# A change to a kernel

A Trainium2 kernel in Tile for eight cores. Each change is traced through the code before it is run; then its result is given, and at the end why.

## The inputs

From the reference program:

~~~python
D_MODEL = 1024
BATCH = 1
SEQ = 256
DEPTH = 2
HEAD_DIM = 64
BLK = 128
H_SB = 4
DIL_PATTERNS = ((128, 1), (512, 4), (2048, 16))
H_PER_DIL = 2
H_DIL = H_PER_DIL * len(DIL_PATTERNS)
H_SWA_Q = 6
H_SWA_KV = 2
SWA_WINDOW = 128
N_BUCKETS = 32
MAX_REL_DIST = 2048
N_SOFT_HEADS = H_DIL + H_SWA_Q
D_FF = 2816
RMS_EPS = 1e-6
ADA_CHUNKS = 9
IN_SPLITS = (H_SB * HEAD_DIM, H_SB * HEAD_DIM, H_SB * HEAD_DIM,
             H_DIL * HEAD_DIM, H_DIL * HEAD_DIM, H_DIL * HEAD_DIM,
             H_SWA_Q * HEAD_DIM, H_SWA_KV * HEAD_DIM, H_SWA_KV * HEAD_DIM,
             D_MODEL, D_MODEL, D_MODEL)
D_IN = sum(IN_SPLITS)
kernel_name = 'hybrid_sb_dilated_swa_macaron'
_drawn_inputs = setup_float32
def setup_float32(seed: int = 0) -> dict:
    key = jax.random.key(0)
    ks = jax.random.split(key, 18)
    f32 = jnp.float32
    nrm = lambda k, shape, scale: jax.random.normal(k, shape, f32) * scale
    return {
        'x': nrm(ks[0], (BATCH, SEQ, D_MODEL), 1.0),
        'c': nrm(ks[1], (BATCH, D_MODEL), 1.0),
        'w_ada': nrm(ks[2], (DEPTH, D_MODEL, ADA_CHUNKS * D_MODEL), 0.5 * D_MODEL ** -0.5),
        'b_ada': nrm(ks[3], (DEPTH, ADA_CHUNKS * D_MODEL), 0.02),
        'norm_gain': 1.0 + nrm(ks[4], (DEPTH, 3, D_MODEL), 0.05),
        'w_ffn_gate': nrm(ks[5], (DEPTH, 2, D_MODEL, D_FF), D_MODEL ** -0.5),
        'w_ffn_up': nrm(ks[6], (DEPTH, 2, D_MODEL, D_FF), D_MODEL ** -0.5),
        'w_ffn_down': nrm(ks[7], (DEPTH, 2, D_FF, D_MODEL), D_FF ** -0.5),
        'w_in': nrm(ks[8], (DEPTH, D_MODEL, D_IN), D_MODEL ** -0.5),
        'w_br_sb': nrm(ks[9], (DEPTH, H_SB * HEAD_DIM, D_MODEL), (H_SB * HEAD_DIM) ** -0.5),
        'w_br_dil': nrm(ks[10], (DEPTH, H_PER_DIL * HEAD_DIM, D_MODEL), (H_PER_DIL * HEAD_DIM) ** -0.5),
        'w_br_swa': nrm(ks[11], (DEPTH, H_SWA_Q * HEAD_DIM, D_MODEL), (H_SWA_Q * HEAD_DIM) ** -0.5),
        'w_out': nrm(ks[12], (DEPTH, D_MODEL, D_MODEL), D_MODEL ** -0.5),
        'sinks': nrm(ks[13], (DEPTH, H_SWA_Q), 0.5),
        'rel_bias': nrm(ks[14], (N_BUCKETS, N_SOFT_HEADS), 0.5),
        'final_gain': 1.0 + nrm(ks[15], (D_MODEL,), 0.05),
    }
def setup_float32(seed=0):
    import zlib
    import numpy as np
    out = dict(_drawn_inputs(seed))
    spreads = {}
    factors = {'norm_gain': 2.844, 'sinks': 8.0}
    for name, (base, spread) in spreads.items():
        noise = np.random.default_rng([zlib.crc32(name.encode()), seed]).standard_normal(out[name].shape)
        drawn = base * np.exp(spread * noise) if base else spread * noise
        out[name] = __import__('jax').numpy.asarray(drawn.astype(out[name].dtype))
    for name, factor in factors.items():
        out[name] = (out[name] * factor).astype(out[name].dtype)
    return out
def setup_inputs():
    return {k: jnp.asarray(v).astype(jnp.bfloat16) for k, v in setup_float32(0).items()}
~~~

## The kernel

This version passes the check below. Lines that stand in the diff are not repeated here, as marked.

~~~python
import math
import numpy as np
import ml_dtypes
import concourse.bass as bass
from concourse import mybir
BF = mybir.dt.bfloat16
F32 = mybir.dt.float32
I32 = mybir.dt.int32
AF = mybir.ActivationFunctionType
OP = mybir.AluOpType
AX = mybir.AxisListType
G8 = [list(range(8))]
# ... lines 13 to 18 stand in the diff
    return {
        "c": (None, ALLC),
        "w_ada": (None, ALLC, None),
        "w_ffn_gate": (None, None, None, ALLC),
        "w_ffn_up": (None, None, None, ALLC),
        "w_ffn_down": (None, None, ALLC, None),
    }
def _bucket(n):
    n = np.asarray(n)
    nf = np.maximum(n, 1).astype(np.float32)
    large = 16 + (np.log(nf / np.float32(16)) / np.float32(math.log(2048 / 16)) * np.float32(16)).astype(np.int32)
    return np.where(n < 16, n, np.minimum(large, 31))
def _constants():
    bf = ml_dtypes.bfloat16
    oh = np.zeros((8, 33, 4, 384), np.float32)
    flag = np.zeros((8, 128, 8), np.float32)
    for core in range(8):
        dil = core < 2
        for i in range(384):
            rel = 255 - i
            for u, g in enumerate((0, 2, 1)):
                if dil:
                    w, d = ((128, 1), (512, 4), (2048, 16))[g]
                    ok = rel >= 0 and rel % d == 0 and rel <= w
                else:
                    ok = g == 0 and 0 <= rel <= 127
                oh[core, int(_bucket(rel)) if ok else 32, u, i] = 1.0
            if rel < 1:
                oh[core, 32, 3, i] = 1.0
        flag[core, :, 0] = 0.0 if dil else -1.0e30
        flag[core, :, 1] = 1.0 if dil else 0.0
        flag[core, :, 2] = 0.0 if dil else 1.0
        flag[core, :, 3] = NEG if dil else 0.0
        flag[core, 0:64, 4] = 1.0
        flag[core, 64:128, 4] = -0.5
        flag[core, :, 5] = 0.125
        flag[core, :, 6] = 1.0
        flag[core, 0:64, 7] = 0.125
        flag[core, 64:128, 7] = 1.0
    idn = np.eye(128, dtype=np.float32)
    mats = np.stack([idn, idn[::-1]], axis=1).astype(bf)
    return oh.reshape(8, 33, 1536).astype(bf), flag, mats
def _rev(a):
    step, n = a.ap[-1]
    return bass.AP(tensor=a.tensor, offset=a.offset + (n - 1) * step, ap=[*[list(z) for z in a.ap[:-1]], [-step, n]])
def kernel(tc, ins, outs):
    nc = tc.nc
    oh_n, flag_n, mats_n = _constants()
    oh_d = nc.inline_tensor(oh_n, name="c_onehot")
    flag_d = nc.inline_tensor(flag_n, name="c_flag")
    mats_d = nc.inline_tensor(mats_n, name="c_mats")
    toep = nc.dram_tensor("toep", [1536], BF, kind="Internal")
    pid = nc.partition_id()
    sl = (pid + 6) % 8
    nt = sl // 6
    kv = sl // 3
    is7 = sl // 7
    f0 = pid * 128
    V = nc.vector
    S_ = nc.scalar
    flight = []
    def load(out, in_):
        i = nc.sync.dma_start(out=out, in_=in_)
        if len(flight) >= 3:
            tc.add_manual_dep(i.ins, flight[-3].ins.name, DEP, reason="pace")
        flight.append(i)
# ... lines 85 to 93 stand in the diff
        load(ada[0][:, 0:3072], ins["w_ada"][0, :, 0:3072])
        mats = wp.tile([128, 2, 128], BF, name="mats")
        load(mats[:], mats_d[:])
        idn, anti = mats[:, 0, :], mats[:, 1, :]
        bad = wp.tile([72, 2, 128], BF, name="bad")
        load(bad[:], ins["b_ada"].rearrange("l (n p) -> n l p", p=128))
        gn = wp.tile([56, 128], BF, name="gn")
        load(gn[0:48, :], ins["norm_gain"].rearrange("l j (n p) -> (l j n) p", p=128))
        load(gn[48:56, :], ins["final_gain"].rearrange("(n p) -> n p", p=128))
        xo = wp.tile([128, 2, 128], BF, name="xo")
        load(xo[:], ins["x"][0].rearrange("(t p) n -> p t n", p=128)[:, :, bass.ds(f0, 128)])
        wg, wu, wd, win, wb, wo = {}, {}, {}, {}, {}, {}
        def load_gu(l, f):
            wg[l, f] = fp.tile([128, 8, 352], BF, tag="wg", name=f"wg{l}{f}")
            wu[l, f] = fp.tile([128, 8, 352], BF, tag="wu", name=f"wu{l}{f}")
            for w_, s_ in ((wg, "w_ffn_gate"), (wu, "w_ffn_up")):
                src = ins[s_][l, f].rearrange("(k p) n -> p k n", p=128)
                for a in range(2):
                    load(w_[l, f][:, 4 * a:4 * a + 4], src[:, 4 * a:4 * a + 4])
        def load_d(l, f):
            wd[l, f] = fp.tile([128, 3, 1024], BF, tag="wd", name=f"wd{l}{f}")
            load(wd[l, f][:, 0:2, :], ins["w_ffn_down"][l, f, 0:256].rearrange("(k p) n -> p k n", p=128))
            load(wd[l, f][0:96, 2, :], ins["w_ffn_down"][l, f, 256:352])
        def load_attn(l):
            wi = ins["w_in"][l].rearrange("(k p) n -> p k n", p=128)
            w = win[l] = wp.tile([128, 8, 960], BF, name=f"win{l}")
            offs = [
                (0, sl * 64 + 1920 - nt * 1536), (64, sl * 64 + nt * 512),
                (128, kv * 64 + 2304 - nt * 1280 + is7 * 64), (192, sl * 64 + 256 + nt * 640),
                (256, pid * 64 + 1024), (320, pid * 64 + 1408),
                (384, kv * 64 + 2432 - nt * 1024 + is7 * 64), (448, sl * 64 + 512 + nt * 768), (512, pid * 64 + 1792),
            ]
            for d, o in offs:
                load(w[:, :, d:d + 64], wi[:, :, bass.ds(o, 64)])
            for b in range(3):
                load(w[:, :, 576 + 128 * b:704 + 128 * b], wi[:, :, bass.ds(f0 + 2560 + 1024 * b, 128)])
        def load_out(l):
            a = wb[l] = wp.tile([128, 8, 128], BF, name=f"wb{l}")
            cols = bass.ds(f0, 128)
            load(a[0:64, 0:2], ins["w_br_dil"][l].rearrange("(h d) n -> d h n", d=64)[:, :, cols])
            load(a[0:64, 2:8], ins["w_br_swa"][l].rearrange("(h d) n -> d h n", d=64)[:, :, cols])
            load(a[64:128, 2:6], ins["w_br_sb"][l].rearrange("(h d) n -> d h n", d=64)[:, :, cols])
            wo[l] = wp.tile([128, 8, 128], BF, name=f"wo{l}")
            load(wo[l][:], ins["w_out"][l].rearrange("(k p) n -> p k n", p=128)[:, :, cols])
        load_gu(0, 0)
        load_d(0, 0)
        ones_c = wp.tile([128, 1], BF, name="ones_c")
        V.memset(ones_c[:], 1.0)
        ones8 = wp.tile([8, 128], F32, name="ones8")
        V.memset(ones8[:], 1.0)
        halft = wp.tile([128, 256], F32, name="halft")
        V.memset(halft[:], 0.5)
        idf = wp.tile([128, 128], F32, name="idf")
        Fs = [wp.tile([128, 130], F32, name="F0"), wp.tile([128, 258], F32, name="F1")]
        for h in range(2):
            V.memset(Fs[h][:, 128 * (h + 1):128 * (h + 1) + 1], 1.0)
        csf = wp.tile([128, 4], F32, name="csf")
        sc = wp.tile([128, 2], BF, name="sc")
        S_.activation(csf[:, 0:1], cs[:], AF.Tanh, scale=0.5)
        V.tensor_scalar(out=csf[:, 1:2], in0=csf[:, 0:1], scalar1=0.5, scalar2=0.5, op0=OP.mult, op1=OP.add)
        V.tensor_tensor(out=csf[:, 2:3], in0=csf[:, 1:2], in1=cs[:], op=OP.mult)
        V.tensor_copy(out=sc[:, 0:1], in_=csf[:, 2:3])
        V.tensor_tensor(out=csf[:, 3:4], in0=csf[:, 2:3], in1=sc[:, 0:1], op=OP.subtract)
        V.tensor_copy(out=sc[:, 1:2], in_=csf[:, 3:4])
        modf = wp.tile([128, 2, 72], F32, name="modf")
        mown = wp.tile([128, 2, 9], F32, name="mown")
        badT = wp.tile([128, 144], F32, name="badT")
        def mod_send(l, a, b):
            n = b - a
            pm = bank("pm")
            for i, c in enumerate(range(a, b)):
                nc.tensor.matmul(pm[:, 2 * i:2 * i + 2], ada[l][:, c * 128:(c + 1) * 128], sc[:], start=True, stop=True)
            ms = wp.tile([128, n], F32, name=f"ms{l}{a}")
            V.tensor_reduce(ms[:], pm[:, 0:2 * n].rearrange("p (f two) -> p f two", two=2), axis=AX.X, op=OP.add)
            mr = wp.tile([128, 8, n], F32, name=f"mr{l}{a}")
            with tc.collective(replica_groups=G8, shared_outs=[mr[:]], sems=1, stream="M") as cc:
                inc = cc.remote_dma_broadcast_einops(mr[:], ms[:], remote_sem=cc.sems[0], repeat="R p f -> S p R f")
                cc.wait_inc(cc.sems[0], inc, acquire=[mr[:]])
            return mr
        def mod_recv(mr, l, a, b):
            n = b - a
            ma = wp.tile([128, n], F32, name=f"ma{l}{a}")
            V.tensor_reduce(ma[:], mr[:].rearrange("p r f -> p f r"), axis=AX.X, op=OP.add)
            V.tensor_tensor(out=modf[:, l, a:b], in0=ma[:], in1=badT[:, l * 72 + a:l * 72 + b], op=OP.add)
            v = modf[:, l, a:b].rearrange("p (c r) -> p c r", r=8)
            V.tensor_copy(out=mown[:, l, a // 8:b // 8].unsqueeze(2), in_=v[:, :, bass.ds(pid, 1)])
        mr0 = mod_send(0, 0, 24)
        pb = bank("pb", BF)
        for l in range(2):
            nc.tensor.transpose(pb[:, l * 72:(l + 1) * 72], bad[:, l, :], idn[0:72, 0:72])
        nc.tensor.transpose(pb[:, 144:200], gn[:], idn[0:56, 0:56])
        V.tensor_copy(out=badT[:], in_=pb[:, 0:144])
# ... lines 186 to 192 stand in the diff
        for h in range(2):
            nc.tensor.transpose(px[:, h * 128:(h + 1) * 128], xo[:, h, :], idn)
        for h in range(2):
            x0 = hp.tile([128, 128], F32, name="xT")
            V.tensor_copy(out=x0[:], in_=px[:, h * 128:(h + 1) * 128])
            xs.append(x0)
        s1 = wp.tile([128, 6], F32, name="s1")
        m2h = wp.tile([128, 6], F32, name="m2h")
# ... lines 201 to 207 stand in the diff
            sq = hp.tile([128, 128], BF, name="sq")
            S_.activation(sq[:], x[:], AF.Square)
# ... lines 210 to 216 stand in the diff
            pay = hp.tile([128, 130], BF, name="pay")
            V.tensor_copy(out=pay[:, 128:130], in_=mown[:, l, 3 * jj:3 * jj + 1].broadcast_to([128, 2]))
            V.tensor_scalar(out=pay[:, 0:128], in0=x[:], scalar1=s1[:, i:i + 1], scalar2=None, op0=OP.mult)
            sr = sumsq(x, h)
            H = hp.tile([128, 8, 130], BF, name="H")
            ss = hp.tile([8, 128], F32, name="ss")
            with tc.collective(replica_groups=G8, shared_outs=[H[:], ss[:]], sems=2, stream=f"h{h}") as cc:
                i1 = cc.remote_dma_broadcast_einops(H[:], pay[:], remote_sem=cc.sems[0], repeat="R p f -> S p R f")
                i2 = cc.remote_dma_broadcast_einops(ss[:], sr[:], remote_sem=cc.sems[1], repeat="R p f -> S (R p) f")
                cc.wait_inc(cc.sems[0], i1, acquire=[H[:]])
                cc.wait_inc(cc.sems[1], i2, acquire=[ss[:]])
            return H, ss
# ... lines 229 to 247 stand in the diff
        def residual(pz, x, i):
            xn = hp.tile([128, 128], F32, name="xT")
            V.scalar_tensor_tensor(out=xn[:], in0=pz[:, 0:128], scalar=m2h[:, i:i + 1], in1=x[:], op0=OP.mult, op1=OP.add)
            return xn
# ... lines 252 to 259 stand in the diff
            nn = 129 if h == 0 else 128
            pgs = []
            for c, n in enumerate(FCH):
                pg = bank("pg")
                for e, w_ in enumerate((wg[l, f], wu[l, f])):
                    for k in range(8):
                        nc.tensor.matmul(pg[0:n, 256 * e:256 * e + nn], w_[:, k, c * 128:c * 128 + n], H[:, k, 0:nn], start=(k == 0 and e == 0), stop=(k == 7 and e == 1))
                if c == 0:
                    rs = row_scale(rc)
# ... lines 269 to 274 stand in the diff
                    V.tensor_copy(out=bc[0:n, 0:2].unsqueeze(2), in_=pv[:, :, 128:129])
                    V.tensor_scalar(out=bc[0:n, 2:3], in0=pg[0:n, 128:129], scalar1=0.5, scalar2=None, op0=OP.mult)
                    shared[l, f, c] = bc
                bc = shared[l, f, c]
                t12 = ap.tile([128, 2, 128], F32, name="t12")
                V.tensor_tensor(out=t12[0:n], in0=pv[:, :, 0:128], in1=bc3(rs, 2, n), op=OP.mult)
                th = ap.tile([128, 128], F32, name="thf")
                S_.activation(th[0:n], t12[0:n, 0], AF.Tanh, bias=bc[0:n, 2:3], scale=0.5)
                tb = ap.tile([128, 128], F32, name="t1b")
                S_.activation(tb[0:n], t12[0:n, 0], AF.Identity, bias=bc[0:n, 0:1])
                yy = ap.tile([128, 128], F32, name="yy")
# ... lines 286 to 301 stand in the diff
            return residual(pz, x, i)
        flag = wp.tile([128, 8], F32, name="flag")
        rb = wp.tile([33, 4], BF, name="rb")
        oh = wp.tile([33, 1536], BF, name="oh")
        snk = wp.tile([128, 2], BF, name="snk")
        snf = wp.tile([128, 2], F32, name="snf")
        Bt = wp.tile([128, 4, 256], BF, name="Bt")
        def attn_consts():
            load(flag[:], flag_d[bass.ds(pid, 1)].rearrange("o p f -> (o p) f"))
            load(oh[:], oh_d[bass.ds(pid, 1)].rearrange("o p f -> (o p) f"))
            V.memset(rb[:], 0.0)
            V.memset(rb[32:33, :], NEG)
            for g, ho in enumerate(((sl + 6) % 12, pid + 4, pid + 2)):
                load(rb[0:32, g:g + 1], ins["rel_bias"][:, bass.ds(ho, 1)])
            for l in range(2):
                load(snk[:, l:l + 1], ins["sinks"][l:l + 1, bass.ds(sl % 6, 1)].broadcast_to([128, 1]))
            fr = wp.tile([1, 1536], BF, name="fr")
            for g in range(4):
                pf = bank("pf")
                nc.tensor.matmul(pf[0:1, 0:384], rb[:, g:g + 1], oh[:, g * 384:(g + 1) * 384], start=True, stop=True)
                V.tensor_copy(out=fr[:, g * 384:(g + 1) * 384], in_=pf[0:1, 0:384])
            load(toep[:].unsqueeze(0), fr[:])
            load(Bt[:], bass.AP(tensor=toep, offset=0, ap=[[1, 128], [384, 4], [1, 256]]))
            V.tensor_scalar(out=snf[:], in0=snk[:], scalar1=flag[:, 2:3], scalar2=flag[:, 3:4], op0=OP.mult, op1=OP.add)
        m0b = wp.tile([128, 2, 8], BF, name="m0b")
        def v_bias(l):
            V.tensor_copy(out=m0b[:, l, :], in_=modf[:, l, 24:32])
            p = bank("pvb")
            for k in range(8):
                nc.tensor.matmul(p[:, 0:192], m0b[:, l, k:k + 1].broadcast_to([128, 128]), win[l][:, k, 384:576], start=(k == 0), stop=(k == 7))
# ... lines 332 to 339 stand in the diff
            wd_ = 128 * nk
            rc = col_scale(ss)
            pq = bank("pqk")
            for b in range(3):
                for k in range(8):
                    nc.tensor.matmul(pq[:, 129 * b:129 * b + nn], w[:, k, 128 * b:128 * b + 128], H[:, k, 0:nn], start=(k == 0 and b == 0), stop=(k == 7 and b == 2))
            rs = row_scale(rc)
            pqv = pq[:, 0:387].rearrange("p (b f) -> p b f", f=129)
            if h == 0:
                bq = ap.tile([128, 3], F32, name="bq")
                V.tensor_tensor(out=bq[:].unsqueeze(2), in0=pqv[:, :, 128:129], in1=flag[:, 5:8].unsqueeze(2), op=OP.mult)
                shared["bq", l] = bq
                shared["K", l], shared["K2", l], shared["V", l] = [], [], []
            bq = shared["bq", l]
            qk = ap.tile([128, 3, 128], F32, name="qkf")
            V.tensor_tensor(out=qk[:], in0=pqv[:, :, 0:128], in1=bc3(rs, 3), op=OP.mult)
            qkb = hp.tile([128, 3, 128], BF, name="qkb")
            for b in range(3):
                S_.activation(qkb[:, b, :], qk[:, b, :], AF.Identity, bias=bq[:, b:b + 1], scale=flag[:, 5 + b:6 + b])
            pk = bank("pk")
            nc.tensor.matmul(pk[0:64, 0:128], idn[:, 64:128], qkb[:, 2, :], start=True, stop=True)
            k2 = hp.tile([64, 128], BF, name="k2")
# ... lines 362 to 424 stand in the diff
            for g, vs in enumerate((0, 2, 1)):
                for c in range(nk):
                    nc.tensor.matmul(po[0:64, 0:128], Vs[c][:, 64 * vs:64 * vs + 64], PT[:, g, c, :], start=(g == 0 and c == 0), stop=(g == 2 and c == nk - 1))
            oT = ap.tile([128, 128], BF, name="oT")
            V.tensor_scalar(out=oT[:], in0=po[:, 0:128], scalar1=flag[:, 4:5], scalar2=None, op0=OP.mult)
            O = ap.tile([128, 8, 128], BF, name="O")
# ... lines 431 to 445 stand in the diff
            for r in range(2, 6):
                nc.tensor.matmul(pbs[:, 0:128], A[64:128, r, :], O[64:128, r, :], start=(r == 2), stop=(r == 5))
            for b, rr in ((0, (0, 1)), (1, (2, 3, 4, 5, 6, 7))):
                for r in rr:
                    nc.tensor.matmul(pbr[:, b * 128:(b + 1) * 128], A[0:64, r, :], O[0:64, r, :], start=(r == 0), stop=(r == 7))
            prod = ap.tile([128, 3, 128], F32, name="prod")
            V.scalar_tensor_tensor(out=prod[:, 0], in0=tg[:, 0], scalar=1.0, in1=pbs[:, 0:128], op0=OP.add, op1=OP.mult)
            V.scalar_tensor_tensor(out=prod[:, 1:3].rearrange("p b f -> p (b f)"), in0=tg[:, 1:3].rearrange("p b f -> p (b f)"), scalar=1.0, in1=pbr[:, 0:256], op0=OP.add, op1=OP.mult)
            mg = ap.tile([128, 128], BF, name="mg")
            V.tensor_tensor(out=prod[:, 0, :], in0=prod[:, 0, :], in1=prod[:, 1, :], op=OP.add)
            V.tensor_tensor(out=mg[:], in0=prod[:, 0, :], in1=prod[:, 2, :], op=OP.add)
            M = ap.tile([128, 8, 128], BF, name="M")
# ... lines 458 to 509 stand in the diff
            py = bank("py", BF)
            nc.tensor.transpose(py[:, 0:128], y[:], idn)
            yt = hp.tile([128, 128], BF, name="yt")
            V.tensor_copy(out=yt[:], in_=py[:, 0:128])
            Y = hp.tile([128, 8, 128], BF, name="Y")
            ss = hp.tile([8, 128], F32, name="ss")
            with tc.collective(replica_groups=G8, shared_outs=[Y[:], ss[:]], sems=2, stream=f"h{h}") as cc:
                i1 = cc.remote_dma_broadcast_einops(Y[:], yt[:], remote_sem=cc.sems[0], repeat="R p f -> S p R f")
# ... lines 518 to 525 stand in the diff
~~~

## The check

Each version is built for the chip and then run in the instruction-level simulator with its race detector on. The run must end, and the outputs must be finite and agree with the reference within bounds. A version can fail by a data race, a semaphore race, a deadlock, NaN or inf, wrong values, a read of memory that it has not written, or a refusal by the build. The simulator fills memory that was never written with NaN and refuses most reads of bytes that still belong to an earlier tile. Tile gives a tile its slot at its first write; tiles of one tag take their slots in the order in which the code first writes them, while other ready work may be reordered; a deadlock over slots is found when the kernel is built.

## Change 1, to the kernel above

~~~diff
--- before.py
+++ after.py
@@ -13,6 +13,8 @@
 ALLC = ("core_a", "core_b", "hbm")
 NEG = -1.0e9
 EPS = 1e-6
+ET = mybir.EngineType
+ENGS = {ET.PE, ET.DVE, ET.Activation, ET.Pool, ET.SP}
 FCH = (128, 128, 96)
 DEP = mybir.DependencyInfo(mybir.DependencyClass.Sync, mybir.DependencyReason.DATA)
 def input_shard_spec():
@@ -85,9 +87,12 @@
         return i
     with tc.sbuf_pool(name="w", bufs=1) as wp, tc.sbuf_pool(name="f", bufs=2) as fp, \
             tc.sbuf_pool(name="ad", bufs=1) as adp, tc.sbuf_pool(name="a", bufs=2) as ap, \
-            tc.sbuf_pool(name="h", bufs=4) as hp, tc.psum_pool(name="ps", bufs=8) as pp:
+            tc.sbuf_pool(name="h", bufs=4) as hp, tc.psum_pool(name="ps", bufs=6) as pp, \
+            tc.psum_pool(name="pb", bufs=1) as pbig, tc.manual_schedule(engines=ENGS):
         def bank(name, dt=F32):
             return pp.tile([128, 512 if dt == F32 else 1024], dt, tag="bank", name=name)
+        def big(name):
+            return pbig.tile([128, 1024], F32, tag="big", name=name)
         cs = wp.tile([128, 1], BF, name="cs")
         load(cs[:], ins["c"].rearrange("o p -> p o"))
         ada = {0: adp.tile([128, 9216], BF, tag="ada", name="ada0")}
@@ -186,7 +191,7 @@
         gown = wp.tile([128, 7], F32, name="gown")
         gall = wp.tile([128, 7, 8], F32, name="gall")
         V.tensor_copy(out=gall[:], in_=pb[:, 144:200].rearrange("p (a r) -> p a r", r=8))
-        V.tensor_scalar(out=gown[:].unsqueeze(2), in0=gall[:, :, bass.ds(pid, 1)], scalar1=32.0, scalar2=None, op0=OP.mult)
+        V.tensor_scalar(out=gown[:].unsqueeze(2), in0=gall[:, :, bass.ds(pid, 1)], scalar1=2.0, scalar2=None, op0=OP.mult)
         V.tensor_copy(out=idf[:], in_=idn)
         px = bank("px", BF)
         xs = []
@@ -201,7 +206,7 @@
         def mod_own(l, jj):
             i = l * 3 + jj
             V.tensor_scalar(out=s1[:, i:i + 1], in0=mown[:, l, 3 * jj + 1:3 * jj + 2], scalar1=1.0, scalar2=gown[:, i:i + 1], op0=OP.add, op1=OP.mult)
-            V.tensor_scalar(out=m2h[:, i:i + 1], in0=mown[:, l, 3 * jj + 2:3 * jj + 3], scalar1=0.5, scalar2=None, op0=OP.mult)
+            V.tensor_scalar(out=m2h[:, i:i + 1], in0=mown[:, l, 3 * jj + 2:3 * jj + 3], scalar1=0.5 if jj == 1 else 0.25, scalar2=None, op0=OP.mult)
         mod_recv(mr0, 0, 0, 24)
         mod_own(0, 0)
         def sumsq(x, h):
@@ -210,7 +215,7 @@
             pq = bank("pq")
             nc.tensor.matmul(pq[0:1, 0:128], ones_c[:], sq[:], start=True, stop=True)
             sr = hp.tile([1, 128], F32, name="sr")
-            S_.copy(sr[:], pq[0:1, 0:128])
+            S_.activation(sr[:], pq[0:1, 0:128], AF.Copy, bias=128 * EPS)
             return sr
         def gather_h(x, l, jj, h):
             i = l * 3 + jj
@@ -229,19 +234,18 @@
         def col_scale(ss):
             pc = bank("pc")
             nc.tensor.matmul(pc[:, 0:1], ss[:], ones8[:, 0:1], start=True, stop=True)
-            z = hp.tile([128, 4], F32, name="nw")
-            y = hp.tile([128, 1], F32, name="rc")
-            V.tensor_scalar(out=z[:, 0:1], in0=pc[:, 0:1], scalar1=1024 * EPS, scalar2=None, op0=OP.add)
-            V.tensor_scalar(out=y[:].bitcast(I32), in0=z[:, 0:1].bitcast(I32), scalar1=1, scalar2=None, op0=OP.logical_shift_right)
-            V.tensor_scalar(out=y[:].bitcast(I32), in0=y[:].bitcast(I32), scalar1=-1.0, scalar2=float(0x5F3759DF), op0=OP.mult, op1=OP.add)
-            for _ in range(3):
-                V.scalar_tensor_tensor(out=z[:, 1:2], in0=y[:], scalar=z[:, 0:1], in1=y[:], op0=OP.mult, op1=OP.mult)
-                V.tensor_scalar(out=z[:, 1:2], in0=z[:, 1:2], scalar1=-0.5, scalar2=1.5, op0=OP.mult, op1=OP.add)
-                V.tensor_tensor(out=y[:], in0=y[:], in1=z[:, 1:2], op=OP.mult)
+            z = pc[:, 0:1]
+            y = hp.tile([128, 5], F32, name="rc")
+            V.tensor_scalar(out=y[:, 0:1].bitcast(I32), in0=z.bitcast(I32), scalar1=-0.5, scalar2=float(0x5F3759DF), op0=OP.mult, op1=OP.add)
+            V.scalar_tensor_tensor(out=y[:, 1:2], in0=z, scalar=y[:, 0:1], in1=y[:, 0:1], op0=OP.mult, op1=OP.mult)
+            V.scalar_tensor_tensor(out=y[:, 2:3], in0=y[:, 1:2], scalar=3.0, in1=y[:, 0:1], op0=OP.subtract, op1=OP.mult)
+            V.scalar_tensor_tensor(out=y[:, 3:4], in0=z, scalar=y[:, 2:3], in1=y[:, 2:3], op0=OP.mult, op1=OP.mult)
+            V.scalar_tensor_tensor(out=y[:, 4:5], in0=y[:, 3:4], scalar=12.0, in1=y[:, 2:3], op0=OP.subtract, op1=OP.mult)
+            y = y[:, 4:5]
             return y
         def row_scale(y):
             pr = bank("pr")
-            nc.tensor.matmul(pr[:, 0:128], y[:].broadcast_to([128, 128]), idf[:], start=True, stop=True)
+            nc.tensor.matmul(pr[:, 0:128], y.broadcast_to([128, 128]), idf[:], start=True, stop=True)
             rs = hp.tile([128, 128], F32, name="rs")
             S_.copy(rs[:], pr[:, 0:128])
             return rs
@@ -252,8 +256,7 @@
         def bc3(rs, n, parts=128):
             return rs[0:parts].unsqueeze(1).broadcast_to([parts, n, 128])
         shared = {}
-        def ffn(x, l, f, jj, h):
-            H, ss = gather_h(x, l, jj, h)
+        def ffn(x, H, ss, l, f, jj, h):
             i = l * 3 + jj
             rc = col_scale(ss)
             act = ap.tile([128, 3, 128], BF, name="act")
@@ -269,6 +272,8 @@
                 pgs.append(pg)
             for c, n in enumerate(FCH):
                 pg = pgs[c]
+                if c == 1:
+                    yield
                 pv = pg[0:n].rearrange("p (e f) -> p e f", e=2)
                 if h == 0:
                     bc = ap.tile([128, 3], F32, name=f"bc{c}")
@@ -286,16 +291,17 @@
                 V.scalar_tensor_tensor(out=yy[0:n], in0=t12[0:n, 1], scalar=bc[0:n, 1:2], in1=tb[0:n], op0=OP.add, op1=OP.mult)
                 V.scalar_tensor_tensor(out=act[0:n, c, :], in0=th[0:n], scalar=1.0, in1=yy[0:n], op0=OP.add, op1=OP.mult)
             D = ap.tile([128, 8, 128], BF, name="D")
-            pd = [bank("pd") for _ in range(2)]
+            pd = big("pd")
             for c, n in enumerate(FCH):
                 for m in range(8):
-                    nc.tensor.matmul(pd[m // 4][:, (m % 4) * 128:(m % 4 + 1) * 128], wd[l, f][0:n, c, m * 128:(m + 1) * 128], act[0:n, c, :], start=(c == 0 and m % 4 == 0), stop=(c == 2 and m % 4 == 3))
-            V.tensor_copy(out=D[:, 0:4].rearrange("p a b -> p (a b)"), in_=pd[0][:])
-            S_.copy(D[:, 4:8].rearrange("p a b -> p (a b)"), pd[1][:])
+                    nc.tensor.matmul(pd[:, m * 128:(m + 1) * 128], wd[l, f][0:n, c, m * 128:(m + 1) * 128], act[0:n, c, :], start=(c == 0 and m % 4 == 0), stop=(c == 2 and m % 4 == 3))
+            V.tensor_copy(out=D[:, 0:4].rearrange("p a b -> p (a b)"), in_=pd[:, 0:512])
+            S_.copy(D[:, 4:8].rearrange("p a b -> p (a b)"), pd[:, 512:1024])
             Rv = ap.tile([128, 8, 128], BF, name="Rv")
             with tc.collective(replica_groups=G8, shared_outs=[Rv[:]], sems=1, stream=f"h{h}") as cc:
                 inc = cc.remote_dma_broadcast_einops(Rv[:], D[:], remote_sem=cc.sems[0], rearrange="R p S f -> S p R f")
                 cc.wait_inc(cc.sems[0], inc, acquire=[Rv[:]])
+            yield
             pz = bank("pz")
             for r in range(8):
                 nc.tensor.matmul(pz[:, 0:128], idn, Rv[:, r, :], start=(r == 0), stop=(r == 7))
@@ -332,8 +338,7 @@
             bv = wp.tile([128, 192], F32, name=f"bv{l}")
             S_.copy(bv[:], p[:, 0:192])
             return bv
-        def attn(x, l, h, bv):
-            H, ss = gather_h(x, l, 1, h)
+        def attn(x, H, ss, l, h):
             w = win[l]
             nn = 129 if h == 0 else 128
             nk = h + 1
@@ -362,63 +367,64 @@
             V.tensor_copy(out=k2[:], in_=pk[0:64, 0:128])
             shared["K", l].append(qkb)
             shared["K2", l].append(k2)
+            if h == 0:
+                shared["bv", l] = v_bias(l)
+            bv = shared["bv", l]
             pv = bank("pv")
             for k in range(8):
                 nc.tensor.matmul(pv[:, 0:192], H[:, k, 0:128], w[:, k, 384:576], start=(k == 0), stop=(k == 7))
             Vt = hp.tile([128, 192], BF, name="Vt")
-            V.scalar_tensor_tensor(out=Vt[:], in0=pv[:, 0:192], scalar=rc[:, 0:1], in1=bv[:], op0=OP.mult, op1=OP.add)
+            V.scalar_tensor_tensor(out=Vt[:], in0=pv[:, 0:192], scalar=rc, in1=bv[:], op0=OP.mult, op1=OP.add)
             shared["V", l].append(Vt)
             Ks, K2s, Vs = shared["K", l], shared["K2", l], shared["V", l]
-            Sb = [bank("s01"), bank("s23")]
-            def sv(g, c=None):
-                o = (g % 2) * 256
-                b = Sb[g // 2]
-                return b[:, o:o + wd_] if c is None else b[:, o + 128 * c:o + 128 * c + 128]
+            Sb = big("S")
+            Sv = Sb[:].rearrange("p (g f) -> p g f", g=4)
             for e in range(2):
-                nc.tensor.matmul(Sb[e][:].rearrange("p (g f) -> p g f", g=2)[:, :, 0:wd_], anti, Bt[:, 2 * e:2 * e + 2, 256 - wd_:256], start=True, stop=False)
+                nc.tensor.matmul(Sv[:, 2 * e:2 * e + 2, 0:wd_], anti, Bt[:, 2 * e:2 * e + 2, 256 - wd_:256], start=True, stop=False)
             for g, lo in ((0, 0), (1, 0), (2, 64), (3, 64)):
                 for c in range(nk):
                     lh = qkb[lo:lo + 64, 0, :] if g != 1 else qkb[0:64, 2, :]
                     rh = Ks[c][lo:lo + 64, 1, :] if g != 1 else K2s[c][:]
-                    nc.tensor.matmul(sv(g, c), lh, rh, start=False, stop=(c == nk - 1 and g in (1, 3)))
+                    nc.tensor.matmul(Sv[:, g, 128 * c:128 * c + 128], lh, rh, start=False, stop=(c == nk - 1 and g in (1, 3)))
+            yield
             pgt = bank("pgt")
             for b in range(3):
                 for k in range(8):
                     nc.tensor.matmul(pgt[:, 129 * b:129 * b + nn], w[:, k, 576 + 128 * b:704 + 128 * b], H[:, k, 0:nn], start=(k == 0 and b == 0), stop=(k == 7 and b == 2))
             pgv = pgt[:, 0:387].rearrange("p (b f) -> p b f", f=129)
+            mx = ap.tile([128, 4], F32, name="mx")
+            V.tensor_reduce(mx[:, 0:1], Sv[:, 0:3, 0:wd_], axis=AX.XY, op=OP.max)
+            V.tensor_scalar(out=mx[:, 1:2], in0=mx[:, 0:1], scalar1=snf[:, l:l + 1], scalar2=-1.0, op0=OP.max, op1=OP.mult)
             u = ap.tile([128, 256], F32, name="u")
-            S_.activation(u[:, 0:wd_], sv(3), AF.Tanh, scale=-0.5)
+            S_.activation(u[:, 0:wd_], Sv[:, 3, 0:wd_], AF.Tanh, scale=-0.5)
+            P = ap.tile([128, 4, 256], BF, name="P")
+            den = ap.tile([128, 4], F32, name="den")
+            S_.activation(P[:, 0:3, 0:wd_], Sv[:, 0:3, 0:wd_], AF.Exp, bias=mx[:, 1:2], accum_out=den[:, 0:1])
+            S_.activation(den[:, 1:2], snf[:, l:l + 1], AF.Exp, bias=mx[:, 1:2])
             V.tensor_scalar(out=u[:, 0:wd_], in0=u[:, 0:wd_], scalar1=1.0, scalar2=None, op0=OP.add)
             F = Fs[h]
             V.tensor_tensor_scan(_rev(F[:, 0:wd_]), _rev(u[:, 0:wd_]), halft[:, 0:wd_], 1.0, OP.mult, OP.mult)
-            P = ap.tile([128, 4, 256], BF, name="P")
             V.scalar_tensor_tensor(out=P[:, 3, 0:wd_], in0=u[:, 0:wd_], scalar=2.0, in1=F[:, 1:wd_ + 1], op0=OP.subtract, op1=OP.mult)
-            m3 = ap.tile([128, 3], F32, name="m3")
-            V.tensor_reduce(m3[:, 0:2], Sb[0][:].rearrange("p (g f) -> p g f", g=2)[:, :, 0:wd_], axis=AX.X, op=OP.max)
-            V.tensor_reduce(m3[:, 2:3], sv(2), axis=AX.X, op=OP.max)
-            mx = ap.tile([128, 1], F32, name="mx")
-            V.tensor_reduce(mx[:], m3[:], axis=AX.X, op=OP.max)
-            V.tensor_scalar(out=mx[:], in0=mx[:], scalar1=flag[:, 0:1], scalar2=snf[:, l:l + 1], op0=OP.add, op1=OP.max)
-            nM = ap.tile([128, 3], F32, name="nM")
-            V.tensor_scalar(out=nM[:], in0=m3[:], scalar1=mx[:, 0:1], scalar2=-1.0, op0=OP.max, op1=OP.mult)
-            den = ap.tile([128, 3], F32, name="den")
-            for g in range(3):
-                S_.activation(P[:, g, 0:wd_], sv(g), AF.Exp, bias=nM[:, g:g + 1], accum_out=den[:, g:g + 1])
-            es = ap.tile([128, 3], F32, name="es")
-            S_.activation(es[:], nM[:], AF.Exp, bias=snf[:, l:l + 1])
-            dj = ap.tile([128, 1], F32, name="dj")
-            V.tensor_reduce(dj[:], den[:], axis=AX.X, op=OP.add)
-            V.scalar_tensor_tensor(out=es[:], in0=den[:], scalar=flag[:, 2:3], in1=es[:], op0=OP.mult, op1=OP.add)
-            V.scalar_tensor_tensor(out=es[:], in0=dj[:].broadcast_to([128, 3]), scalar=flag[:, 1:2], in1=es[:], op0=OP.mult, op1=OP.add)
-            V.reciprocal(es[:], es[:])
-            for g in range(3):
-                V.tensor_scalar(out=P[:, g, 0:wd_], in0=P[:, g, 0:wd_], scalar1=es[:, g:g + 1], scalar2=None, op0=OP.mult)
-            pt = bank("pt", BF)
+            if h == 0:
+                gb = ap.tile([128, 3], F32, name="gb")
+                V.tensor_scalar(out=gb[:].unsqueeze(2), in0=pgv[:, :, 128:129], scalar1=0.5, scalar2=None, op0=OP.mult)
+                shared["gb", l] = gb
+            gb = shared["gb", l]
+            V.tensor_tensor(out=den[:, 2:3], in0=den[:, 0:1], in1=den[:, 1:2], op=OP.add)
+            V.reciprocal(den[:, 3:4], den[:, 2:3])
+            dg = ap.tile([128, 128], BF, name="dg")
+            V.tensor_scalar(out=dg[:], in0=idn, scalar1=den[:, 3:4], scalar2=None, op0=OP.mult)
+            tg = ap.tile([128, 3, 128], F32, name="tg")
+            V.tensor_tensor(out=tg[:], in0=pgv[:, :, 0:128], in1=bc3(rs, 3), op=OP.mult)
+            yield
+            pts = [bank("pta"), bank("ptb")]
             PT = ap.tile([128, 4, 2, 128], BF, name="PT")
-            for g in (3, 0, 1, 2):
+            for g in (3, 2, 0, 1):
                 for c in range(nk):
-                    nc.tensor.transpose(pt[:, (g * nk + c) * 128:(g * nk + c + 1) * 128], P[:, g, c * 128:(c + 1) * 128], idn)
-            V.tensor_copy(out=PT[:, :, 0:nk, :], in_=pt[:, 0:512 * nk].rearrange("p (g c f) -> p g c f", g=4, c=nk))
+                    nc.tensor.matmul(pts[g // 2][:, ((g % 2) * nk + c) * 128:((g % 2) * nk + c + 1) * 128], P[:, g, c * 128:(c + 1) * 128], idn if g == 3 else dg[:], start=True, stop=True)
+            ptv = [p[:, 0:256 * nk].rearrange("p (g c f) -> p g c f", g=2, c=nk) for p in pts]
+            S_.copy(PT[:, 2:4, 0:nk, :], ptv[1])
+            V.tensor_copy(out=PT[:, 0:2, 0:nk, :], in_=ptv[0])
             po = bank("po")
             for c in range(nk):
                 nc.tensor.matmul(po[64:128, 0:128], Vs[c][:, 64:128], PT[:, 3, c, :], start=(c == 0), stop=(c == nk - 1))
@@ -431,15 +437,9 @@
             with tc.collective(replica_groups=G8, shared_outs=[O[:]], sems=1, stream=f"h{h}") as cc:
                 inc = cc.remote_dma_broadcast_einops(O[:], oT[:], remote_sem=cc.sems[0], repeat="R p f -> S p R f")
                 cc.wait_inc(cc.sems[0], inc, acquire=[O[:]])
-            if h == 0:
-                gb = ap.tile([128, 3], F32, name="gb")
-                V.tensor_scalar(out=gb[:].unsqueeze(2), in0=pgv[:, :, 128:129], scalar1=0.5, scalar2=None, op0=OP.mult)
-                shared["gb", l] = gb
-            gb = shared["gb", l]
-            tg = ap.tile([128, 3, 128], F32, name="tg")
-            V.tensor_tensor(out=tg[:], in0=pgv[:, :, 0:128], in1=bc3(rs, 3), op=OP.mult)
             for b in range(3):
                 S_.activation(tg[:, b, :], tg[:, b, :], AF.Tanh, bias=gb[:, b:b + 1], scale=0.5)
+            yield
             A = wb[l]
             pbr = bank("pbr")
             pbs = bank("pbs")
@@ -458,52 +458,12 @@
             with tc.collective(replica_groups=G8, shared_outs=[M[:]], sems=1, stream=f"h{h}") as cc:
                 inc = cc.remote_dma_broadcast_einops(M[:], mg[:], remote_sem=cc.sems[0], repeat="R p f -> S p R f")
                 cc.wait_inc(cc.sems[0], inc, acquire=[M[:]])
+            yield
             pz = bank("pz")
             for k in range(8):
                 nc.tensor.matmul(pz[:, 0:128], wo[l][:, k, :], M[:, k, :], start=(k == 0), stop=(k == 7))
             return residual(pz, x, l * 3 + 1)
-        def halves(fn, *a):
-            for h in range(2):
-                xs[h] = fn(xs[h], *a, h)
-        attn_consts()
-        load(ada[0][:, 3072:6144], ins["w_ada"][0, :, 3072:6144])
-        load_attn(0)
-        load_out(0)
-        load(ada[0][:, 6144:9216], ins["w_ada"][0, :, 6144:9216])
-        load_gu(0, 1)
-        load_d(0, 1)
-        V.tensor_scalar(out=m2h[:, 0:1], in0=m2h[:, 0:1], scalar1=0.5, scalar2=None, op0=OP.mult)
-        halves(ffn, 0, 0, 0)
-        mod_recv(mod_send(0, 24, 48), 0, 24, 48)
-        mod_own(0, 1)
-        bv0 = v_bias(0)
-        mod_recv(mod_send(0, 48, 72), 0, 48, 72)
-        mod_own(0, 2)
-        V.tensor_scalar(out=m2h[:, 2:3], in0=m2h[:, 2:3], scalar1=0.5, scalar2=None, op0=OP.mult)
-        ada[1] = adp.tile([128, 9216], BF, tag="ada", name="ada1")
-        for a in range(3):
-            load(ada[1][:, a * 3072:(a + 1) * 3072], ins["w_ada"][1, :, a * 3072:(a + 1) * 3072])
-        load_gu(1, 0)
-        load_d(1, 0)
-        load_attn(1)
-        load_out(1)
-        for h in range(2):
-            xs[h] = attn(xs[h], 0, h, bv0)
-        halves(ffn, 0, 1, 2)
-        mod_recv(mod_send(1, 0, 72), 1, 0, 72)
-        for jj in range(3):
-            mod_own(1, jj)
-        for i in (3, 5):
-            V.tensor_scalar(out=m2h[:, i:i + 1], in0=m2h[:, i:i + 1], scalar1=0.5, scalar2=None, op0=OP.mult)
-        load_gu(1, 1)
-        load_d(1, 1)
-        halves(ffn, 1, 0, 0)
-        bv1 = v_bias(1)
-        for h in range(2):
-            xs[h] = attn(xs[h], 1, h, bv1)
-        halves(ffn, 1, 1, 2)
-        for h in range(2):
-            x = xs[h]
+        def final(x, h):
             y = hp.tile([128, 128], BF, name="y")
             V.tensor_scalar(out=y[:], in0=x[:], scalar1=gown[:, 6:7], scalar2=None, op0=OP.mult)
             sr = sumsq(x, h)
@@ -518,8 +478,72 @@
                 i2 = cc.remote_dma_broadcast_einops(ss[:], sr[:], remote_sem=cc.sems[1], repeat="R p f -> S (R p) f")
                 cc.wait_inc(cc.sems[0], i1, acquire=[Y[:]])
                 cc.wait_inc(cc.sems[1], i2, acquire=[ss[:]])
+            yield
             rc = col_scale(ss)
             ot = hp.tile([128, 8, 128], BF, name="ot")
-            V.tensor_scalar(out=ot[:, 0:4], in0=Y[:, 0:4], scalar1=rc[:, 0:1], scalar2=None, op0=OP.mult)
-            S_.activation(ot[:, 4:8], Y[:, 4:8], AF.Copy, scale=rc[:, 0:1])
+            V.tensor_scalar(out=ot[:, 0:4], in0=Y[:, 0:4], scalar1=rc, scalar2=None, op0=OP.mult)
+            S_.activation(ot[:, 4:8], Y[:, 4:8], AF.Copy, scale=rc)
             nc.sync.dma_start(out=outs[0][0, h * 128:(h + 1) * 128, :], in_=ot[:].rearrange("p r f -> p (r f)"))
+        def net(h):
+            x = xs[h]
+            H, ss = gather_h(x, 0, 0, h)
+            yield
+            for l in range(2):
+                x = yield from ffn(x, H, ss, l, 0, 0, h)
+                H, ss = gather_h(x, l, 1, h)
+                yield
+                x = yield from attn(x, H, ss, l, h)
+                H, ss = gather_h(x, l, 2, h)
+                yield
+                x = yield from ffn(x, H, ss, l, 1, 2, h)
+                if l == 0:
+                    H, ss = gather_h(x, 1, 0, h)
+                    yield
+            yield from final(x, h)
+        mrs = {}
+        def send(l, a, b):
+            mrs[l, a] = mod_send(l, a, b)
+        def recv(l, a, b):
+            mod_recv(mrs[l, a], l, a, b)
+            for jj in range(a // 24, b // 24):
+                mod_own(l, jj)
+        def pre(h, i):
+            if (h, i) == (0, 1):
+                load(ada[0][:, 3072:6144], ins["w_ada"][0, :, 3072:6144])
+                load_attn(0)
+                load_out(0)
+                load(ada[0][:, 6144:9216], ins["w_ada"][0, :, 6144:9216])
+                load_gu(0, 1)
+                load_d(0, 1)
+            if (h, i) == (1, 1):
+                attn_consts()
+                send(0, 24, 48)
+            if (h, i) == (0, 3):
+                recv(0, 24, 48)
+            if (h, i) == (0, 4):
+                load_gu(1, 0)
+                load_d(1, 0)
+            if (h, i) == (0, 6):
+                send(0, 48, 72)
+                ada[1] = adp.tile([128, 9216], BF, tag="ada", name="ada1")
+                for a in range(3):
+                    load(ada[1][:, a * 3072:(a + 1) * 3072], ins["w_ada"][1, :, a * 3072:(a + 1) * 3072])
+                load_attn(1)
+                load_out(1)
+            if (h, i) == (0, 8):
+                recv(0, 48, 72)
+            if (h, i) == (0, 10):
+                send(1, 0, 72)
+            if (h, i) == (0, 11):
+                recv(1, 0, 72)
+            if (h, i) == (0, 12):
+                load_gu(1, 1)
+                load_d(1, 1)
+        nets = [net(0), net(1)]
+        order = [(0, 0), (1, 0), (0, 1)]
+        for i in range(2, 24):
+            order += [(0, i), (1, i - 1)]
+        order.append((1, 23))
+        for h, i in order:
+            pre(h, i)
+            next(nets[h], None)
~~~

### Trace

1. The hunks, in order.
 - `ENGS`: an engine set for `tc.manual_schedule`.
 - Pools: "bank" 8 to 6 slots, a new tag "big" with one slot of `[128, 1024]` F32.
 - `gown` factor 32 to 2; `m2h` 0.5 or 0.25; `sr` gets a bias of `128 * EPS`.
 - `col_scale`: rewritten Newton on `pc`, `y` now `[128, 5]`; `row_scale` takes an AP.
 - `ffn`, `attn`: generators with yields; `pd` and the scores move to "big".
 - Softmax: one joint maximum and denominator; `dg` normalises inside the transposing matmuls; `pta`, `ptb` are F32.
 - Driver: `net`, `pre`, `order` interleave both halves.

2. PSUM space. "bank" is 2 KiB, six times, which is 6 banks. `big` is 1024 × 4 = 4096 bytes, 2 banks. The total is 8 banks, the Trainium skill's limit per partition. Do matmuls cross a bank? In `pd`, m=3 ends at column 512 and m=4 starts there. Each bank has its own start at `m % 4 == 0`, c=0. In `Sv`, g has width 256, so g=0,1 lie in bank 0 and g=2,3 in bank 1. Each bias matmul `Sv[:, 2 * e:2 * e + 2, 0:wd_]` starts one bank and the score matmuls add with start=False. No second start falls inside either open group.

3. Step numbering. `net` yields once after the first gather. Layer 0 yields 2 (ffn) + 1 + 4 (attn) + 1 + 2 + 1 = 11. Layer 1 yields 10, `final` 1. That is 23 yields and 24 calls, 0 to 23. `order` gives h=0 calls 0, 1, 2..23 and h=1 calls 0, 1..22, 23. Both generators finish. Calls: 1 and 2 ffn, 3 residual and gather, 4 scores, 5 softmax, 6 PV and O, 7 branches and M, 8 residual and gather, 9 and 10 ffn, 11 gather, 12 to 22 the same for layer 1, 23 the output.

4. Can the single "big" slot deadlock? `Sb` is written in call 4 and last read in call 5 (`mx`, `u`, `P`). Between (0,4) and (0,5) runs (1,3), which uses `pz` and `pq` only. Between (1,4) and (1,5) runs (0,6), which uses `pts` and `po`. `pd` is written and copied out inside call 2. Layer 1: (0,15), (1,14), (0,16) repeats the first case. Each tile's last reader precedes the next first write in code.

5. Do the six "bank" slots suffice? Call 1 makes `pc`, three `pg`, and `pr`; `pg1` and `pg2` live over the yield. For h=1, (0,3) comes between and makes `pz` and `pq`: four live at most. For h=0 call 9, (1,8) does the same. Call 4 makes `pc`, `pqk`, `pr`, `pk`, `pvb`, `pv`, each read within the call. `pgt` is read fully in call 5, as `gb` and `tg` are now computed before the yield. No tile waits for a reader behind six younger tiles.

6. SBUF tiles over yields, with "a" at 2 slots. `act` lives over calls 1–2, `Rv` 2–3, `O` and `M` one yield each. `P`, `dg` live over 5–6, `tg` over 5–7. h=0 frees its `tg` at (0,7), and h=1 opens its own at (1,5): two live. `bc0` is written at (0,1) and read at (1,1); `gb` is written at (0,5) and last read at (1,6). `K`, `K2`, `V` need two per layer of four slots. `H` of the attention is read in calls 4 and 5 and has four slots. All within the slots.

7. Weights, two slots per tag. `load_gu(1, 0)` and `load_d(1, 0)` stand before (0,4); they need tiles (0,0), last read by (1,1) and (1,2). The order is (0,3), (1,2), (0,4), so those reads are already in code. `load_gu(1, 1)` and `load_d(1, 1)` before (0,12) need (0,1), last read at (1,9) and (1,10); (1,10) directly precedes (0,12). `ada1` follows `send(0, 48, 72)`, the last reader of `ada0`.

8. Are modulation values there before use? gather(0,1) runs in call 3 and `recv(0, 24, 48)` in `pre(0,3)`, sent at (1,1). gather(0,2) runs in call 8, with `recv(0, 48, 72)` before it. gather(1,0) runs in call 11, with `recv(1, 0, 72)` before it, calling `mod_own` for jj 0..2. `v_bias(0)` in (0,4) reads `modf[:, 0, 24:32]`, filled at (0,3). `Bt`, `flag`, `snf` come from `attn_consts` at (1,1), before (0,4). `toep` is loaded back into `Bt` after being written, both through traced accesses as earlier.

9. Normalisation constants. With z the sum, `y1 = z*y0*y0`, then `(y1 - 3) * y0` is −2·n1, n1 being one Newton step. Then z·4·n1² less 12, times −2·n1, equals 8·n1·(3 − z·n1²) = 16·n2. The result is 16/sqrt(z), and `gown` at 2 makes 32/sqrt(z), as before. Eight cores each add `128 * EPS`, 1024·EPS in all. The initial error of 3.4 % becomes about 0.17 %, then about 5e-6. The one-instruction seed multiplies the integer by −0.5; the dropped bits are far below that. `pc` is the only PSUM tensor input in these instructions, satisfying the skill's limit of one.

10. The 0.25 and 0.5. Old: 0.5 everywhere and again 0.5 for indices 0, 2, 3, 5, which are jj 0 and 2. New: 0.5 for jj=1, else 0.25. Equal.

11. Does the joint softmax change the SWA cores? There groups 1 and 2 are masked by row 32 (−1e9) at every position, since `ok` needs g == 0. Their exponentials are 0 and never set the maximum, since the diagonal of group 0 is open. So joint maximum and sum equal group 0's own, plus the sink `exp(snf - M)`. On dilated cores `snf` is −1e9, its exponential is 0, and the old code summed all three groups too. `mx[:, 1:2]` is −max(scores, sink), so every exponent is at most 0 and the denominator is at least about 1. Scaled sinks cannot overflow.

12. `dg`. `matmul(lhsT=P, rhs=dg)` gives P[q,k]/den[q] at [k,q]: the transpose, normalised per query. For g=3 the plain `idn` is used, as that group has no denominator. The bf16 rounding of 1/den costs at most about 0.4 %, of the order of the old rounding of scaled P. With nk=2 the last column is (1·2+1)·128+128 = 512, within a bank. Every matmul is start=True and nothing accumulates there; clearing bits leaves written data.

13. Operand legality. ScalarE reads `Sv[:, 0:3]` over two banks, and a single instruction may read several. DVE's reduce and ACT's `Tanh` touch the same bank; both go through one traced tile, so an order is placed. `accum_out` sums along the free dimensions, 3 × `wd_`. The `AF.Copy` bias is an immediate, which the activation form takes. In `tensor_scalar` for `mx`, `snf` is a `[128, 1]` F32 scalar.

14. In-order engines. Any queue waiting on something later in its own code? The sync queue's `toep` write waits for `fr`, from PE reading `rb` and `oh`, whose loads are earlier. The `ada1` load waits for PE work already in code. All cores trace the same sequence of streams h0, h1 and M, so peers meet in one order. The inside of `manual_schedule` is not printed.

15. Weighing. The riskiest access is `big("S")` held over a yield with one slot; it closes with `order += [(0, i), (1, i - 1)]`, which puts only calls without "big" in between. Next is the weight reload at (0,12), closed by (1,10) coming just before. The scaling algebra closes at 16 × 2 = 32. No fault was found; the forecast is a pass, the remaining doubt being the builder's handling of the manual schedule.

Verdict before the run: it passes the check (chance of passing: 83 in 100).

### Result

The version passed the check.

## Why change 1 passed

A near version deadlocked:

~~~text
concourse.bass_interp.DeadlockException: Deadlock detected!
Tile pt_932 (needed by I-934, InstMatmult from kernel.py::424) is waiting for a slot of tag 'big' of pool 'pb' (bufs=1); all of that tag's slots are held by S_866.
Tile wg11_1516 (needed by I-1518, InstDMACopy from kernel.py::83) is waiting for a slot of tag 'wg' of pool 'f' (bufs=2); all of that tag's slots are held by wg01_290, wg10_647.
If the tiles on a line above must be live at the same time, raise bufs= for their tag or give some of them another tag.
Core 0, ins I-935, InstMatmult from kernel.py::424 deadlocked waiting for instruction I-934, InstMatmult from kernel.py::424 to start in instruction I-935
[cut]
~~~

From that version to this one:

~~~diff
--- before.py
+++ after.py
@@ -418,12 +418,12 @@
             V.tensor_tensor(out=tg[:], in0=pgv[:, :, 0:128], in1=bc3(rs, 3), op=OP.mult)
             yield
-            pt = big("pt")
+            pts = [bank("pta"), bank("ptb")]
             PT = ap.tile([128, 4, 2, 128], BF, name="PT")
-            for g in (3, 0, 1, 2):
+            for g in (3, 2, 0, 1):
                 for c in range(nk):
-                    nc.tensor.matmul(pt[:, (g * nk + c) * 128:(g * nk + c + 1) * 128], P[:, g, c * 128:(c + 1) * 128], idn if g == 3 else dg[:], start=True, stop=True)
-            ptv = pt[:, 0:512 * nk].rearrange("p (g c f) -> p g c f", g=4, c=nk)
-            S_.copy(PT[:, 2:4, 0:nk, :], ptv[:, 2:4])
-            V.tensor_copy(out=PT[:, 0:2, 0:nk, :], in_=ptv[:, 0:2])
+                    nc.tensor.matmul(pts[g // 2][:, ((g % 2) * nk + c) * 128:((g % 2) * nk + c + 1) * 128], P[:, g, c * 128:(c + 1) * 128], idn if g == 3 else dg[:], start=True, stop=True)
+            ptv = [p[:, 0:256 * nk].rearrange("p (g c f) -> p g c f", g=2, c=nk) for p in pts]
+            S_.copy(PT[:, 2:4, 0:nk, :], ptv[1])
+            V.tensor_copy(out=PT[:, 0:2, 0:nk, :], in_=ptv[0])
             po = bank("po")
             for c in range(nk):
~~~

The riskiest resource is tag "big", which has one slot (`pbig`, `bufs=1`). `Sb = big("S")` is written in call 4 and last read in call 5, across a `yield`. `order += [(0, i), (1, i - 1)]` gives (1,4), (0,6), (1,5), so half 1's scores still hold the slot while half 0 transposes in call 6. This version is right because `pts = [bank("pta"), bank("ptb")]` takes those tiles from "bank", which has six slots.

The near version had `pt = big("pt")` there, with the same `order`. Its message says `pt_932` waits for a slot of tag 'big' and that all slots are held by `S_866`. That is half 1's S from (1,4): with one slot, and the tiles of a tag first written in code order, the holder is the "big" tile written just before `pt`. Its last readers, the `V.tensor_reduce`, `Tanh` and `Exp` of (1,5), come later in code than half 0's copies out of `pt`. Those copies wait for the matmuls into `pt`, and the matmuls wait for S to be released. With the engines likely held to code order under `tc.manual_schedule(engines=ENGS)`, that is a cycle.

The `wg11_1516` line is likely a consequence: `wg01_290` would be released by calls never reached.

The rule is the message's: a tile that finds its tag's slots all held waits for a release.

The trace in hindsight. The forecast was right. Step 4 decided it: it set S over (1,4) to (1,5) against (0,6), "which uses `pts` and `po`", exactly where the near version broke. 

Step 15 credits `order` alone, which is incomplete, since the near version's printed differences leave `order` as it is; the choice of "bank" for `pta` and `ptb` is the other half. Step 5 did not count `pta`, `ptb` and `po` in call 6, the `pm` that `send(0, 48, 72)` makes before (0,6), or the one that `send(1, 0, 72)` makes before (0,10), while two `pg` tiles of (0,9) are still open. The result settles that six slots suffice. Step 14 left the inside of `manual_schedule` open; the pass settles that this order builds and runs in the simulator, and nothing about a chip.

To carry over. When two halves are interleaved by generators under a manual schedule, list for each single-slot tag the tiles held across a `yield`, and check that no call placed in between first writes another tile of that tag.
